# A change to a kernel

A Trainium2 kernel in raw Bass. Each change is traced through the code before it is run; then its result is given, and at the end why.

## The inputs

From the reference program:

~~~python
D_MODEL = 1024
BATCH = 1
SEQ = 256
DEPTH = 2
MEM_LEN = 256
N_EVEN = (DEPTH + 1) // 2
N_ODD = DEPTH // 2
EPS = 1e-6
NEG_BIG = -1e30
TINY = 1e-30
HGRN_HEADS = 4
HGRN_DK = 128
HGRN_DV = 128
HGRN_WIDTH = HGRN_HEADS * HGRN_DK
HGRN_CHUNK = 64
CONV_CH = D_MODEL - HGRN_WIDTH
CONV_WIDTH = 31
EVEN_IN = 4 * HGRN_WIDTH + 2 * CONV_CH
DA_HEADS = 8
DA_HEAD_DIM = 64
DA_VDIM = 2 * DA_HEAD_DIM
ODD_IN = 3 * DA_HEADS * 2 * DA_HEAD_DIM
Q_BLOCK = 128
REL_BUCKETS = 32
REL_MAX_DIST = 128
XA_HEADS = 4
XA_HEAD_DIM = D_MODEL // XA_HEADS
N_GROUPS = 4
EXPERTS_PER_GROUP = 4
N_EXPERTS = N_GROUPS * EXPERTS_PER_GROUP
TOP_K = 2
EXPERT_FF = 512
kernel_name = "hybrid_hgrn2_conv_diffattn_hmoe"
_drawn_inputs = setup_inputs
def setup_inputs(seed: int = 0) -> dict:
    key = jax.random.key(seed)
    ks = iter(jax.random.split(key, 40))
    nrm = lambda shape, scale: jax.random.normal(next(ks), shape, jnp.float32) * scale
    gain = lambda shape: 1.0 + nrm(shape, 0.05)
    D = D_MODEL
    return {
        "x": nrm((BATCH, SEQ, D), 1.0),
        "mem": nrm((BATCH, MEM_LEN, D), 1.0),
        "rel_bias": nrm((REL_BUCKETS, DA_HEADS), 0.5),
        "mem_norm_g": gain((D,)),
        "final_norm_g": gain((D,)),
        "hgrn_lb": nrm((N_EVEN, HGRN_WIDTH), 0.5),
        "norm_mix_g": gain((DEPTH, D)),
        "norm_xattn_g": gain((DEPTH, D)),
        "norm_ffn_g": gain((DEPTH, D)),
        "even_w_in": nrm((N_EVEN, D, EVEN_IN), D ** -0.5),
        "even_w_out": nrm((N_EVEN, HGRN_HEADS * HGRN_DV + CONV_CH, D), (HGRN_HEADS * HGRN_DV + CONV_CH) ** -0.5),
        "hgrn_norm_g": gain((N_EVEN, HGRN_DV)),
        "conv_dw": nrm((N_EVEN, CONV_WIDTH, CONV_CH), CONV_WIDTH ** -0.5),
        "conv_db": nrm((N_EVEN, CONV_CH), 0.02),
        "conv_ln_g": gain((N_EVEN, CONV_CH)),
        "conv_ln_b": nrm((N_EVEN, CONV_CH), 0.02),
        "odd_w_qkv": nrm((N_ODD, D, ODD_IN), D ** -0.5),
        "odd_w_out": nrm((N_ODD, DA_HEADS * DA_VDIM, D), (DA_HEADS * DA_VDIM) ** -0.5),
        "lam_q1": nrm((N_ODD, DA_HEAD_DIM), 0.1),
        "lam_k1": nrm((N_ODD, DA_HEAD_DIM), 0.1),
        "lam_q2": nrm((N_ODD, DA_HEAD_DIM), 0.1),
        "lam_k2": nrm((N_ODD, DA_HEAD_DIM), 0.1),
        "subln_g": gain((N_ODD, DA_VDIM)),
        "xa_wq": nrm((DEPTH, D, D), D ** -0.5),
        "xa_wkv": nrm((DEPTH, D, 2 * D), D ** -0.5),
        "xa_wo": nrm((DEPTH, D, D), D ** -0.5),
        "moe_w_grp": nrm((DEPTH, D, N_GROUPS), D ** -0.5),
        "moe_b_grp": nrm((DEPTH, N_GROUPS), 0.01),
        "moe_w_exp": nrm((DEPTH, D, N_EXPERTS), D ** -0.5),
        "moe_b_exp": nrm((DEPTH, N_EXPERTS), 0.01),
        "moe_w1": nrm((DEPTH, N_EXPERTS, D, EXPERT_FF), D ** -0.5),
        "moe_w3": nrm((DEPTH, N_EXPERTS, D, EXPERT_FF), D ** -0.5),
        "moe_w2": nrm((DEPTH, N_EXPERTS, EXPERT_FF, D), EXPERT_FF ** -0.5),
    }
def setup_inputs(seed=0):
    import zlib
    import numpy as np
    out = dict(_drawn_inputs(seed))
    spreads = {}
    factors = {'moe_b_grp': 3.312, 'moe_b_exp': 8.0}
    for name, (base, spread) in spreads.items():
        noise = np.random.default_rng([zlib.crc32(name.encode()), seed]).standard_normal(out[name].shape)
        drawn = base * np.exp(spread * noise) if base else spread * noise
        out[name] = __import__('jax').numpy.asarray(drawn.astype(out[name].dtype))
    for name, factor in factors.items():
        out[name] = (out[name] * factor).astype(out[name].dtype)
    return out
~~~

## The kernel

This version passes the check below. Parts that the changes do not touch are left out, as marked.

~~~python
import math
from contextlib import ExitStack
import numpy as np
import concourse.bass as bass
# ... lines 5 to 10 stand in the diff
P = 128
D, S, M = 1024, 256, 256
KD = D // P
TB = S // P
DEPTH = 2
EPS = 1e-6
# ... lines 17 to 22 stand in the diff
FF = 512
CONVW = 31
PAD = CONVW - 1
HH = 4
DH = 8
# ... lines 28 to 30 left out
RELS = 32
LEVELS = 7
LN_SPLIT = 2.0 ** 60
N_MIX0, N_MEM, N_XA0, N_FFN0, N_MIX1, N_XA1, N_FFN1, N_FINAL = range(8)
DVE_UNITS = (10, 11, 14, 15)
R_DB, R_LNG, R_LNB, R_HG, R_SUB, R_LB = 0, 4, 8, 12, 13, 14
ROWS = 18
NR = NG + NE
O_GAINS = 5 * P + NE
O_VECS = O_GAINS + 7 * KD
O_RBIAS = O_VECS + ROWS
# ... lines 42 to 45 left out
def t5_onehot():
    rel = 2 * P - 1 - np.arange(BW)
    n = np.maximum(rel, 0)
    half = RELS // 2
# ... lines 50 to 71 left out
class Own:
    def __init__(self, eng):
        self.eng, self.base, self.n, self.last = eng, {}, {}, None
    def value(self, sem):
        return self.base.get(sem.name, 0) + self.n.get(sem.name, 0)
    def inc(self, ins, sem):
        self.n[sem.name] = self.n.get(sem.name, 0) + 1
        ins.then_inc(sem, 1)
        self.last = (sem, self.value(sem))
    def wait(self, back=0):
        self.eng.wait_ge(self.last[0], self.last[1] - back)
# ... lines 83 to 88 left out
            assert self.n[s.name] == k, (s.name, self.n[s.name], k)
            self.base[s.name], self.n[s.name] = self.outer[s.name] + times * k, 0
# ... lines 91 to 98 stand in the diff
        x = sb("x", [P, TB, D])
        xs = sb("xs", [P, TB, D])
        hT = sb("hT", [P, KD, S])
        memT = sb("memT", [P, KD, M])
        kmem = sb("kmem", [P, KD, M])
        vmem = sb("vmem", [P, TB, D])
        AR = 13432
        arena = sb("arena", [P, AR])
# ... lines 107 to 110 left out
        ps = ctx.enter_context(nc.psum_tensor("ps", [P, 8, 512], F32))
# ... lines 112 to 114 left out
        gains = small[:, O_GAINS:O_VECS].rearrange("p (n k) -> p n k", k=KD)
        vecs = small[:, O_VECS:O_RBIAS]
# ... lines 117 to 126 left out
        sub = st[:, 124:125]
# ... lines 128 to 131 left out
        def carve(at, shape):
            n = int(np.prod(shape))
            assert at + n <= AR, (at, n)
            v = arena[:, at:at + n]
            if len(shape) == 2:
                return v.rearrange("p (a b) -> p a b", b=shape[1])
# ... lines 138 to 143 stand in the diff
        qh = carve(3072, [1024])
        kh = carve(4096, [1024])
        vh = carve(5120, [TB, 512])
        gh = carve(6144, [TB, 512])
        upad = carve(7168, [HH, PAD + S])
        cacc = carve(8312, [HH, S])
        Ebuf = [carve(1024, [1024]), carve(0, [1024])]
        Qt = [carve(9336, [1024]), carve(10360, [1024])]
        Kt = [carve(11384, [1024]), carve(12408, [1024])]
        scanmask = xs[:, 0, :]
        lntmp = xs[:, 1, :]
        scoresT = xs[:, 0, :].rearrange("p (a b) -> p a b", b=P)
        crossT = carve(0, [HH, P])
# ... lines 157 to 162 stand in the diff
        onehot = early[0:RELS + 1, 256 + DH:]
        t5stage = carve(11384, [BW])[0:DH, :]
        qd = carve(0, [DH, S])
        kd = carve(2048, [DH, S])
        vd = carve(4096, [TB, D])
        biasd = carve(6144, [DH, 2 * P])
        biasrev = carve(4096, [DH, 2 * P])
        sD = [carve(8192, [2, 2, S]), carve(9216, [2, 2, S])]
# ... lines 171 to 179 stand in the diff
        pturn = [carve(1792, [S]), carve(2048, [S])]
        hturn = carve(2304, [S])
# ... lines 182 to 201 left out
        def bank(b):
            return ps[:, b, :]
        def pair(pj):
            b = 2 * (pj % 2)
# ... lines 206 to 218 stand in the diff
            expert_done y_out
# ... lines 220 to 232 stand in the diff
         expert_done, y_out,
         xp, xg, xh, xH, xsil, xhid, xT, xt, xY, xy, xdone, xstep) = (q[n] for n in names)
# ... lines 235 to 253 left out
        def slot(L, u):
            return (L * LAYER_UNITS + u) % SLOTS
        def arrival(L, u):
            return 16 * ((L * LAYER_UNITS + u) // SLOTS + 1)
# ... lines 258 to 261 left out
        def wait_read(eng, L, u):
            s_, v_ = read_count(L, u)
            eng.wait_ge(s_, v_)
        def wait_source(eng, n, blk):
            if n == N_MIX0:
                eng.wait_ge(x_in, 16)
            elif n == N_MEM:
                eng.wait_ge(mem_in, 16)
            elif n in (N_XA0, N_FFN0, N_XA1, N_FFN1):
                wait_read(eng, 0 if n in (N_XA0, N_FFN0) else 1, 11 if n in (N_XA0, N_XA1) else 15)
            else:
                eng.wait_ge(x_new, (2 if n == N_MIX1 else 4) - 1 + blk)
        def norm_buffers(n):
            if n == N_MEM:
                return kmem[:, :, :].rearrange("p a b -> p (a b)").rearrange("p (b d) -> p b d", b=TB), vmem, memT
            return x, xs, hT
# ... lines 278 to 283 stand in the diff
        def _(sp):
            sp.dma_start(x[:, :, :], a["x"][0].rearrange("(b p) d -> p b d", p=P)).then_inc(x_in, 16)
            sp.wait_ge(small_in, 16)
            for L in range(DEPTH):
                for u in range(PROJ):
                    if u >= SLOTS:
                        sp.wait_ge(proj_done, L * PROJ + u - SLOTS + 1)
# ... lines 291 to 294 left out
                    sp.dma_start(ring[:, s_, :].rearrange("p (k n) -> p k n", k=KD),
                                 proj_source(L, u)).then_inc(landed[s_], 16)
                def load_expert(e, j, r):
                    s_ = slot(L, PROJ + EU * j + r)
                    if r < 2:
                        w = a["moe_w1" if r == 0 else "moe_w3"][L]
                        sp.dma_start(ring[:, s_, :],
                                     w[bass.ds(e, 1), :, :].rearrange("e (p k) f -> p (e k f)", k=KD)
                                     ).then_inc(landed[s_], 16)
                    else:
                        w = a["moe_w2"][L]
                        sp.dma_start(ring[:, s_, :].rearrange("p (c n) -> p c n", c=2),
                                     w[bass.ds(e, 1), :, :].rearrange("e (c r m) d -> r (e c) (m d)", c=2, m=2)
                                     ).then_inc(landed[s_], 16)
                for j in range(2):
                    for r in range(EU):
                        sp.wait_ge(proj_done, L * PROJ + PROJ - SLOTS + EU * j + r + 1)
# ... lines 312 to 317 left out
            for b in range(TB):
                sp.wait_ge(y_out, b + 1)
                sp.dma_start(out[0].rearrange("(b p) d -> p b d", p=P)[:, b, :], xs[:, b, :]).then_inc(out_done, 16)
# ... lines 321 to 327 stand in the diff
            own = Own(act)
            act.dma_start(small[:, :], a["small"]).then_inc(small_in, 16)
            act.dma_start(early, a["early"]).then_inc(early_in, 16)
            act.wait_ge(small_in, 16)
            act.dma_start(norm_buffers(N_MEM)[0], a["mem"][0].rearrange("(b p) d -> p b d", p=P)).then_inc(mem_in, 16)
# ... lines 333 to 335 left out
            own.wait()
            act.dma_start(bias_dram.ap(), t5stage).then_inc(t5_stored, 16)
# ... lines 338 to 342 left out
            def norm(n):
                src, dst, _ = norm_buffers(n)
                wait_source(act, n, 0)
                own.inc(s.activation(dst[:, 0, :], src[:, 0, :], ACT.Square, accum_out=ss[:, 0:1]), sq_act)
                act.wait_ge(ms_ready, n + 1)
                own.inc(s.activation(rt, ms, ACT.Sqrt), rt_ready)
# ... lines 349 to 355 stand in the diff
                    own.inc(s.activation(norm_buffers(n)[2][:, k, :], bank(4 + k // 2)[:, (k % 2) * S:(k % 2 + 1) * S],
                                         ACT.Copy, scale=gains[:, n, k:k + 1]), hT_act)
            def read_unit(L, u, dst, func=ACT.Copy):
                act.wait_ge(proj_done, L * PROJ + u + 1)
                own.inc(s.activation(dst, pair(L * PROJ + u), func), proj_read_act)
            def read_unit_T(L, u, dst, func=ACT.Copy):
                act.wait_ge(proj_done, L * PROJ + u + 1)
                own.inc(s.activation(dst, pair(L * PROJ + u).rearrange("p a (f t) -> p (a f) t", f=2), func),
                        proj_read_act)
            def flat(v):
                return v.rearrange("p (a b) -> p a b", a=2)
            def mixer0():
# ... lines 368 to 386 stand in the diff
                read_unit_T(0, 7, kmem[:, 4:8, :])
                level_exp(6)
                read_unit(0, 8, vmem[:, :, 0:512])
                level_exp(7)
                read_unit(0, 9, vmem[:, :, 512:1024])
                level_exp(8)
                act.wait_ge(o_done, 1)
# ... lines 394 to 412 stand in the diff
                else:
                    read_unit(1, u, vmem[:, :, 512 * (u - 8):512 * (u - 7)])
            def mixer1():
# ... lines 416 to 428 stand in the diff
                    act.wait_ge(dat_done, j + 1)
# ... lines 430 to 433 left out
                for j in range(DH):
# ... lines 435 to 444 left out
                    if j >= 1:
# ... lines 446 to 461 stand in the diff
                    for j in range(2):
                        own.inc(s.activation(px[:, c, j, :], bank(4 + c)[:, j * M:(j + 1) * M], ACT.Exp,
                                             bias=xmx[:, 2 * c + j:2 * c + j + 1], scale=1.0 / 16,
                                             accum_out=xsum[:, 2 * c + j:2 * c + j + 1]), xexp_ready)
                for c in range(4):
                    i, hp = c // 2, c % 2
# ... lines 468 to 477 stand in the diff
                norm_T(N_FFN0 if L == 0 else N_FFN1)
# ... lines 479 to 484 left out
                with act.Fori(0, NE // 2) as it:
                    own.enter(it, per)
                    for j in range(2):
# ... lines 488 to 493 left out
                        with act.If(x1 > x0):
                            with act.Fori(x0, x1) as X:
                                act.wait_ge(xH, X + 1)
                                s.activation(silx, bank(4)[:, 0:S], ACT.Silu).then_inc(xsil, 1)
# ... lines 498 to 503 stand in the diff
            norm_T(N_MEM)
# ... lines 505 to 520 left out
        def _(dve):
            v = nc.vector
            own = Own(dve)
            def step(ins, sem_=None):
                own.inc(ins, dve_step if sem_ is None else sem_)
# ... lines 526 to 545 left out
            def norm(n):
                src, dst, _ = norm_buffers(n)
# ... lines 548 to 550 left out
                dve.wait_ge(sq_act, n + 1)
                own.inc(v.tensor_scalar(ms, ss, 1.0 / D, EPS, ALU.mult, ALU.add), ms_ready)
# ... lines 553 to 559 stand in the diff
                    own.inc(v.tensor_scalar(norm_buffers(n)[2][:, k, :], bank(4 + k // 2)[:, (k % 2) * S:(k % 2 + 1) * S],
                                            gains[:, n, k:k + 1], None, ALU.mult), hT_dve)
                own.wait()
            def add_unit(L, u):
                h = (u % 2) * 512
                dve.wait_ge(proj_done, L * PROJ + u + 1)
# ... lines 566 to 573 left out
            def forget():
# ... lines 575 to 578 left out
                own.wait()
# ... lines 580 to 588 left out
            def mixer0():
# ... lines 590 to 593 left out
                def args(lev):
                    b0, b1, m = halves(bcum, lev)
                    e0, e1, _ = halves(Ebuf[lev % 2], lev)
# ... lines 597 to 603 left out
                def mul(lev):
                    q0_, q1_, _ = halves(Qt[lev % 2], lev)
                    k0_, k1_, _ = halves(Kt[lev % 2], lev)
                    e0, e1, _ = halves(Ebuf[lev % 2], lev)
# ... lines 608 to 613 stand in the diff
                    b_ = 4 + 2 * (lev % 2)
                    src = ps[:, b_:b_ + 2, :].rearrange("p a (n t) -> p (a n) t", t=P)
# ... lines 616 to 619 left out
                    else:
                        t_ = lntmp.rearrange("p (n t) -> p n t", t=P)
# ... lines 622 to 624 left out
                def tap():
# ... lines 626 to 637 left out
                    own.wait()
# ... lines 639 to 641 left out
                dve.wait_ge(upad_zero, 1)
                dve.wait_ge(mixc_in, 16)
# ... lines 644 to 653 stand in the diff
                    tap()
# ... lines 655 to 669 left out
                o_ = oh[:, :, :].rearrange("p b (h c) -> p (b h) c", c=P)
                step(v.tensor_tensor(o_, o_, ors[:, 0:8].unsqueeze(2).to_broadcast([P, 8, P]), ALU.mult))
                step(v.tensor_tensor(oh[:, :, :], oh[:, :, :], gh[:, :, :], ALU.mult), on_ready)
                dve.wait_ge(ct_done, 1)
                for b_ in range(TB):
                    own.inc(v.bn_stats(bn[:, 6 * b_:6 * b_ + 6], bank(4 + b_)), dve_step)
                own.wait()
                for b_ in range(TB):
                    own.inc(v.bn_aggr(mv[:, 2 * b_:2 * b_ + 2], bn[:, 6 * b_:6 * b_ + 6]), dve_step)
                own.wait()
                own.inc(v.tensor_scalar(cve, mv.rearrange("p (b t) -> p b t", t=2)[:, :, 1], EPS, None, ALU.add), cv_ready)
                dve.wait_ge(cr_ready, 1)
                step(v.reciprocal(crs, crt))
# ... lines 683 to 688 stand in the diff
                def front(j):
# ... lines 690 to 698 left out
                def back(j):
# ... lines 700 to 707 left out
                    own.wait()
# ... lines 709 to 720 left out
                own.wait()
                head_norm(od, odsq, DH, 2)
                for b_ in range(TB):
# ... lines 724 to 729 stand in the diff
                for c in range(4):
                    dve.wait_ge(xsc_done, 4 * L + c + 1)
# ... lines 732 to 735 left out
                for c in range(4):
                    dve.wait_ge(xexp_ready, 8 * L + 2 * c + 2)
# ... lines 738 to 743 stand in the diff
                n = N_FFN0 if L == 0 else N_FFN1
# ... lines 745 to 807 left out
                def at(t, b_, e):
# ... lines 809 to 862 left out
            def further(e, n):
                x0, x1 = rounds(v, e)
                with dve.If(x1 > x0):
                    with dve.Fori(x0, x1) as X:
# ... lines 867 to 869 left out
                        r_ = rank[:, :, bass.ds(e, 1)]
# ... lines 871 to 905 left out
            dve.wait_ge(fgain_in, 16)
            dve.wait_ge(xs_act, N_FINAL + 1)
# ... lines 908 to 910 left out
        def _(pe):
# ... lines 912 to 914 left out
            t.matmul(bank(4)[0:DH, 0:BW], table, onehot, start=True, stop=True).then_inc(t5_row, 1)
            def norm_T(n):
                dst = norm_buffers(n)[1]
# ... lines 918 to 925 stand in the diff
                    for b in range(TB):
                        at = (k % 2) * S + b * P
                        ins = t.transpose(bank(4 + k // 2)[:, at:at + P],
                                          dst[:, b, :].rearrange("p (r k) -> p k r", k=KD)[:, k, :], ident)
# ... lines 930 to 937 stand in the diff
                    wait_read(pe, *divmod(pj - 2, PROJ))
                pe.wait_ge(landed[slot(L, u)], arrival(L, u))
                w = ring[:, slot(L, u), :].rearrange("p (k n) -> p k n", k=KD)
                dst = pair(pj)
                if transposed:
                    for f in range(4) if part is None else (2 * part, 2 * part + 1):
                        for k in range(KD):
                            ins = t.matmul(dst[:, f // 2, (f % 2) * S:(f % 2 + 1) * S], w[:, k, f * P:(f + 1) * P],
                                           src[:, k, :], start=(k == 0), stop=(k == KD - 1))
                else:
                    for b in range(TB) if part is None else (part,):
                        for k in range(KD):
                            ins = t.matmul(dst[:, b, :], src[:, k, b * P:(b + 1) * P], w[:, k, :],
                                           start=(k == 0), stop=(k == KD - 1))
                if part != 0:
                    ins.then_inc(proj_done, 1)
            def mixer0():
                def level(lev):
# ... lines 956 to 971 left out
                    for i in range(8):
                        at = i * P
# ... lines 974 to 987 stand in the diff
                unit(0, 7, memT, True)
# ... lines 989 to 1006 left out
                pe.wait_ge(conv_done, HH)
# ... lines 1008 to 1011 left out
                ins.then_inc(ct_done, 1)
                pe.wait_ge(on_ready, 1)
                for h in range(HH):
                    for b in range(TB):
                        at = (h % 2) * S + b * P
                        ins = t.transpose(bank(6 + h // 2)[:, at:at + P], oh[:, b, h * P:(h + 1) * P], ident)
                ins.then_inc(ot_done, 1)
                pe.wait_ge(cn_ready, TB)
                for c in range(HH):
                    for b in range(TB):
                        at = (c % 2) * S + b * P
# ... lines 1023 to 1043 stand in the diff
                        pe.wait_ge(dsc_read, 2 * j)
                    for h in range(2):
# ... lines 1046 to 1054 left out
                for j in range(DH):
# ... lines 1056 to 1062 left out
                    for h in range(2):
                        for c in range(i + 1):
                            at = (h * (i + 1) + c) * P
# ... lines 1066 to 1069 left out
                    if j >= 1:
                        pe.wait_ge(do_read, j)
# ... lines 1072 to 1077 left out
                pe.wait_ge(do_read, DH)
                pe.wait_ge(on_ready, 1 + TB)
                for h in range(DH):
                    for b in range(TB):
                        at = (h % 2) * S + b * P
# ... lines 1083 to 1097 stand in the diff
                    i, hp = c // 2, c % 2
                    for j in range(2):
# ... lines 1100 to 1103 left out
                    ins.then_inc(xsc_done, 1)
                for c in range(4):
                    pe.wait_ge(xp_ready, 4 * L + c + 1)
                    for m in range(2):
                        for j in range(2):
                            at = (2 * m + j) * P
                            ins = t.transpose(bank(4 + c)[:, at:at + P], px[:, c, j, m * P:(m + 1) * P], ident)
                    ins.then_inc(xpt_done, 1)
                pe.wait_ge(xpt_read, 4 * (L + 1))
                for f in range(KD):
                    for m in range(2):
                        ins = t.matmul(bank(4 + f // 2)[:, (f % 2) * S:(f % 2 + 1) * S], vmem[:, m, f * P:(f + 1) * P],
# ... lines 1116 to 1124 stand in the diff
                wait_hT(n)
                for b in range(TB):
# ... lines 1127 to 1144 left out
                def first(j, tokens, done, start_sem=None):
# ... lines 1146 to 1163 left out
                def second(j, hidden, dst, swap, done):
                    pe.wait_ge(landed[slot(L, PROJ + EU * j + 2)], where(j, 2))
                    w = ring[:, slot(L, PROJ + EU * j + 2), :].rearrange("p (c m n) -> p c m n", c=2, m=2)
                    for c in range(2):
                        for m in range(2):
                            at = m * P + c * CAP
                            for o in range(2):
                                half = slice(64 * (o ^ swap), 64 * (o ^ swap) + 64)
# ... lines 1172 to 1193 left out
                with pe.Fori(0, NE // 2) as it:
                    for j in range(2):
# ... lines 1196 to 1213 left out
                        with pe.If(x1 > x0):
                            with pe.Fori(x0, x1) as X:
# ... lines 1216 to 1229 left out
                                for b in range(TB):
                                    for o in range(2):
                                        half = slice(64 * o, 64 * o + 64)
# ... lines 1233 to 1287 left out
~~~

## The check

Each version is built for the chip and then run in the instruction-level simulator with its race detector on. The run must end, and the outputs must be finite and agree with the reference within bounds. A version can fail by a data race, a semaphore race, a deadlock, NaN or inf, wrong values, a read of memory that it has not written, or a refusal by the build. The simulator fills memory that was never written with NaN and refuses most reads of bytes that still belong to an earlier tile.

## Change 1, to the kernel above

~~~diff
--- before.py
+++ after.py
@@ -5,6 +5,7 @@
 from concourse import mybir
 F32 = mybir.dt.float32
 I32 = mybir.dt.int32
+R32 = mybir.dt.float32r
 ALU = mybir.AluOpType
 ACT = mybir.ActivationFunctionType
 AX = mybir.AxisListType
@@ -17,6 +18,7 @@
 UNIT = 4096
 SLOTS = 6
 PROJ = 16
+PIECES = 4
 NE, NG, EPG = 16, 4, 4
 EU = 3
 CAP = 64
@@ -91,8 +93,12 @@
 def build(nc, a, out):
     ctx = ExitStack()
     with ctx:
+        offsets = {}
         def sb(name, shape, dt=F32):
+            offsets[name] = (nc.sbuf_base + 31) // 32 * 32
             return ctx.enter_context(nc.sbuf_tensor(name, shape, dt))
+        def in_place_of(name, at, shape):
+            return nc.alloc_sbuf_tensor_at(f"{name}_{at}_r", [P, *shape], R32, offset=offsets[name] + 4 * at)
         def sem(name):
             return ctx.enter_context(nc.semaphore(name))
         ring = sb("ring", [P, SLOTS, UNIT])
@@ -138,6 +144,10 @@
             if len(shape) == 3:
                 return v.rearrange("p (a b c) -> p a b c", b=shape[1], c=shape[2])
             return v
+        hThi = in_place_of("hT", 0, [KD, S])
+        hTlo = {True: in_place_of("arena", 9336, [KD, S]), False: in_place_of("xs", 0, [KD, S])}
+        pieces = {True: (in_place_of("kmem", 0, [PIECES, 512]), in_place_of("vmem", 0, [PIECES, 512])),
+                  False: (in_place_of("arena", 1024, [PIECES, 512]), in_place_of("arena", 3072, [PIECES, 512]))}
         fgate = carve(0, [1024])
         logf = carve(1024, [1024])
         bcum = carve(2048, [1024])
@@ -157,6 +167,7 @@
         oh = carve(9336, [TB, 512])
         ohsq = carve(11384, [TB, 512])
         cnorm = carve(10360, [TB, 512])
+        csilu = carve(11384, [HH, S])
         early = carve(12408, [EARLY])
         lamrow = early[:, 0:256].rearrange("p (i n) -> p i n", i=4)
         table = early[0:RELS + 1, 256:256 + DH]
@@ -171,9 +182,9 @@
         aTD = carve(10240, [2, TB, P])
         odsq = carve(10752, [TB, D])
         od = xs
-        qx = carve(0, [KD, S])
-        px = carve(2048, [4, 2, M])
-        pxT = carve(4096, [TB, 4, S])
+        qx = carve(5120, [KD, S])
+        px = carve(7168, [4, 2, M])
+        pxT = carve(9216, [TB, 4, S])
         hsel = carve(0, [KD, P])
         psel = carve(1024, [TB, P])
         pgate = [carve(1280, [TB, P]), carve(1536, [TB, P])]
@@ -206,13 +217,13 @@
             return ps[:, b:b + 2, :]
         landed = [sem(f"landed{i}") for i in range(SLOTS)]
         names = """x_in mem_in small_in mixc_in early_in t5_stored t5_in
-            fgain_in out_done proj_done proj_read_act proj_read_dve act_step dve_step upad_zero
+            fgain_in out_done piece_hi piece_lo piece_used hi_ready lo_ready qk_zero proj_done proj_read_act proj_read_dve act_step dve_step upad_zero
             t5_row t5_read t5_turned t5_ready lb_zero lb_exp lam_dot lam_exp
-            sq_act ms_ready rt_ready rs_ready xs_act xs_dve tr_done hT_act hT_dve x_new
+            sq_act ms_ready rt_ready rs_ready xs_act xs_dve tr_done cs_ready hT_act hT_dve x_new
             f_ready ln_ready k_ready conv_done arg_ready exp_ready lev_ready
             lev_done lev_read cross_done cross_read o_done o_read o_sq oms_ready ort_ready on_ready
-            ot_done ot_read ct_done cv_ready cr_ready cn_ready cb_done cb_read
-            xsc_done xmax_ready xexp_ready xp_ready xpt_done xpt_read xo_done xo_read
+            ot_done ct_done cv_ready cr_ready cn_ready cb_done
+            xsc_done xmax_ready xexp_ready xp_ready xpt_done xpt_read xo_done
             dsc_done dsc_read dmax_ready dexp_ready da_ready dat_done dat_read do_done do_read
             rl_done rexp_in rexp_ready member_ready rank_done table_ready
             psel_ready g_done hsel_ready h_done sil_ready hid_ready t_done hturn_ready pturn_ready scatter_done y_done ysb_ready
@@ -220,13 +231,13 @@
             xp xg xh xH xsil xhid xT xt xY xy xdone xstep""".split()
         q = {n: sem(n) for n in names}
         (x_in, mem_in, small_in, mixc_in, early_in, t5_stored, t5_in,
-         fgain_in, out_done, proj_done, proj_read_act, proj_read_dve, act_step, dve_step, upad_zero,
+         fgain_in, out_done, piece_hi, piece_lo, piece_used, hi_ready, lo_ready, qk_zero, proj_done, proj_read_act, proj_read_dve, act_step, dve_step, upad_zero,
          t5_row, t5_read, t5_turned, t5_ready, lb_zero, lb_exp, lam_dot, lam_exp,
-         sq_act, ms_ready, rt_ready, rs_ready, xs_act, xs_dve, tr_done, hT_act, hT_dve, x_new,
+         sq_act, ms_ready, rt_ready, rs_ready, xs_act, xs_dve, tr_done, cs_ready, hT_act, hT_dve, x_new,
          f_ready, ln_ready, k_ready, conv_done, arg_ready, exp_ready, lev_ready,
          lev_done, lev_read, cross_done, cross_read, o_done, o_read, o_sq, oms_ready, ort_ready, on_ready,
-         ot_done, ot_read, ct_done, cv_ready, cr_ready, cn_ready, cb_done, cb_read,
-         xsc_done, xmax_ready, xexp_ready, xp_ready, xpt_done, xpt_read, xo_done, xo_read,
+         ot_done, ct_done, cv_ready, cr_ready, cn_ready, cb_done,
+         xsc_done, xmax_ready, xexp_ready, xp_ready, xpt_done, xpt_read, xo_done,
          dsc_done, dsc_read, dmax_ready, dexp_ready, da_ready, dat_done, dat_read, do_done, do_read,
          rl_done, rexp_in, rexp_ready, member_ready, rank_done, table_ready,
          psel_ready, g_done, hsel_ready, h_done, sil_ready, hid_ready, t_done, hturn_ready, pturn_ready, scatter_done, y_done, ysb_ready,
@@ -278,6 +289,30 @@
         def rounds(e_, e):
             return (e_.value_load(xtab[0:1, bass.ds(e, 1)], min_val=0, max_val=64),
                     e_.value_load(xtab[0:1, bass.ds(e + 1, 1)], min_val=0, max_val=64))
+        SPLIT = [u for u in range(PROJ) if not 6 <= u < 10]
+        T_MIX, T_OUT, T_XA, T_XO = range(4)
+        def split_at(L, u):
+            return L * len(SPLIT) + SPLIT.index(u)
+        def piece(L, u, k):
+            hi, lo = pieces[u < 6]
+            return split_at(L, u) * KD + k, hi[:, k % PIECES, :], lo[:, k % PIECES, :]
+        def wait_piece_used(eng, L, u, k):
+            n, k = split_at(L, u), k - PIECES
+            if k < 0:
+                n, k = n - 1, k + KD
+            if n < 0:
+                return
+            if k == KD - 1:
+                L_, i_ = divmod(n, len(SPLIT))
+                eng.wait_ge(proj_done, L_ * PROJ + SPLIT[i_] + 1)
+            else:
+                eng.wait_ge(piece_used, n * (KD - 1) + k + 1)
+        def turn_lo(L, t_):
+            return hTlo[L == 0 and t_ == T_MIX]
+        def norm_turn(n):
+            return {N_MIX0: (0, T_MIX), N_XA0: (0, T_XA), N_MIX1: (1, T_MIX), N_XA1: (1, T_XA)}.get(n)
+        def plain_turns(n):
+            return sum(norm_turn(m) is None for m in range(n + 1))
         TAPS_BEFORE, TAPS_PER_LEVEL = 8, 3
         block = ctx.enter_context(nc.Block())
         @block.sync
@@ -321,7 +356,20 @@
             sp.wait_ge(out_done, 32)
         @block.gpsimd
         def _(pool):
-            nc.gpsimd.memset(upad[:, :, 0:PAD], 0.0).then_inc(upad_zero, 1)
+            g_ = nc.gpsimd
+            g_.memset(upad[:, :, 0:PAD], 0.0).then_inc(upad_zero, 1)
+            for L in range(DEPTH):
+                for u in SPLIT:
+                    for k in range(KD):
+                        n, hi, lo = piece(L, u, k)
+                        pool.wait_ge(piece_hi, n + 1)
+                        g_.tensor_tensor(lo, ring[:, slot(L, u), k * 512:(k + 1) * 512], hi.bitcast(F32),
+                                         ALU.subtract).then_inc(piece_lo, 1)
+                    if (L, u) == (0, 5):
+                        pool.wait_ge(t5_stored, 16)
+                        pool.wait_ge(proj_done, 6)
+                        for b_ in (*Qt, *Kt):
+                            g_.memset(b_, 0.0).then_inc(qk_zero, 1)
         @block.scalar
         def _(act):
             s = nc.scalar
@@ -349,7 +397,23 @@
                 act.wait_ge(rs_ready, n + 1)
                 ins = s.activation(dst[:, 0, :], src[:, 0, :], ACT.Copy, scale=rs[:, 0:1])
                 own.inc(ins, xs_act)
+            def split(L, u, half):
+                for k in range(4 * half, 4 * half + 4):
+                    n, hi, _ = piece(L, u, k)
+                    if k == 0:
+                        act.wait_ge(landed[slot(L, u)], arrival(L, u))
+                    wait_piece_used(act, L, u, k)
+                    own.inc(s.activation(hi, ring[:, slot(L, u), k * 512:(k + 1) * 512], ACT.Copy), piece_hi)
+            def turn_hi(src, b, scale=1.0):
+                own.inc(s.activation(hThi[:, 2 * b:2 * b + 2, :], src, ACT.Copy, scale=scale), hi_ready)
             def norm_T(n):
+                if norm_turn(n) is not None:
+                    for k in range(KD):
+                        if k % 2 == 0:
+                            act.wait_ge(tr_done, 4 * n + k // 2 + 1)
+                        own.inc(s.activation(hThi[:, k, :], bank(4 + k // 2)[:, (k % 2) * S:(k % 2 + 1) * S],
+                                             ACT.Copy, scale=gains[:, n, k:k + 1]), hi_ready if k % 2 else act_step)
+                    return
                 for k in range(4):
                     if k % 2 == 0:
                         act.wait_ge(tr_done, 4 * n + k // 2 + 1)
@@ -368,19 +432,32 @@
                 def level_exp(lev):
                     act.wait_ge(arg_ready, lev)
                     own.inc(s.activation(Ebuf[lev % 2], Ebuf[lev % 2], ACT.Exp), exp_ready)
+                act.wait_ge(tr_done, 4 * (N_MEM + 1))
+                split(0, 0, 0)
+                split(0, 0, 1)
+                split(0, 1, 0)
                 read_unit(0, 0, flat(cacc[:, :, :].rearrange("p a b -> p (a b)")), ACT.Sigmoid)
+                split(0, 1, 1)
+                split(0, 2, 0)
                 read_unit_T(0, 1, upad[:, :, PAD:])
                 constants()
+                split(0, 2, 1)
+                split(0, 3, 0)
                 read_unit(0, 2, flat(fgate), ACT.Sigmoid)
+                split(0, 3, 1)
+                split(0, 4, 0)
+                read_unit(0, 3, flat(qh), ACT.Silu)
                 act.wait_ge(f_ready, 1)
                 own.inc(s.activation(lntmp, lntmp, ACT.Ln), act_step)
                 own.inc(s.activation(logf, logf, ACT.Ln), ln_ready)
-                read_unit(0, 3, flat(qh), ACT.Silu)
+                split(0, 4, 1)
+                split(0, 5, 0)
+                read_unit(0, 4, vh[:, :, :])
+                split(0, 5, 1)
                 level_exp(1)
                 level_exp(2)
-                read_unit(0, 4, vh[:, :, :])
+                read_unit(0, 5, gh[:, :, :], ACT.Sigmoid)
                 level_exp(3)
-                read_unit(0, 5, gh[:, :, :], ACT.Sigmoid)
                 level_exp(4)
                 read_unit_T(0, 6, kmem[:, 0:4, :])
                 level_exp(5)
@@ -394,19 +471,29 @@
                 own.inc(s.activation(oh[:, :, :], ps[:, 4:6, :], ACT.Copy), o_read)
                 own.wait()
                 own.inc(s.activation(ohsq[:, :, :], oh[:, :, :], ACT.Square), o_sq)
+                split(0, 10, 0)
                 act.wait_ge(oms_ready, 1)
                 own.inc(s.activation(ort[:, 0:8], oms[:, 0:8], ACT.Sqrt), ort_ready)
                 act.wait_ge(ot_done, 1)
-                own.inc(s.activation(hT[:, 0:4, :], ps[:, 6:8, :].rearrange("p a (f t) -> p (a f) t", f=2),
-                                     ACT.Copy, scale=vecs[:, R_HG:R_HG + 1]), ot_read)
+                for b in range(2):
+                    turn_hi(bank(6 + b).rearrange("p (f t) -> p f t", f=2), b, vecs[:, R_HG:R_HG + 1])
                 act.wait_ge(cv_ready, 1)
                 own.inc(s.activation(crt, cve, ACT.Sqrt), cr_ready)
                 for c in range(HH):
                     if c % 2 == 0:
                         act.wait_ge(cb_done, c // 2 + 1)
-                    own.inc(s.activation(hT[:, 4 + c, :], bank(4 + c // 2)[:, (c % 2) * S:(c % 2 + 1) * S], ACT.Silu,
+                    own.inc(s.activation(csilu[:, c, :], bank(4 + c // 2)[:, (c % 2) * S:(c % 2 + 1) * S], ACT.Silu,
                                          bias=vecs[:, R_LNB + c:R_LNB + c + 1],
-                                         scale=vecs[:, R_LNG + c:R_LNG + c + 1]), cb_read)
+                                         scale=vecs[:, R_LNG + c:R_LNG + c + 1]), cs_ready)
+                for b in range(2):
+                    act.wait_ge(cs_ready, 2 * b + 2)
+                    turn_hi(csilu[:, 2 * b:2 * b + 2, :], 2 + b)
+                out_units(0)
+            def out_units(L):
+                split(L, 10, 1)
+                split(L, 11, 0)
+                split(L, 11, 1)
+                split(L, 12, 0)
             def read_memory(u):
                 if u < 8:
                     read_unit_T(1, u, kmem[:, 4 * (u - 6):4 * (u - 5), :])
@@ -416,13 +503,18 @@
                 act.wait_ge(t5_stored, 16)
                 act.dma_start(biasrev, bass.AP(bias_dram, 0, [[1, P], [BW, DH], [1, 2 * P]])).then_inc(t5_in, 16)
                 for u in range(4):
+                    split(1, u, 1)
+                    split(1, u + 1, 0)
                     act.wait_ge(proj_done, PROJ + u + 1)
                     dst = (qd if u < 2 else kd)[:, 4 * (u % 2):4 * (u % 2) + 4, :]
                     own.inc(s.activation(dst, pair(PROJ + u).rearrange("p a (f t) -> p (a f) t", f=2), ACT.Copy,
                                          scale=0.125 if u < 2 else 1.0), proj_read_act)
                 act.wait_ge(t5_turned, 1)
                 own.inc(s.activation(biasd, ps[:, 4:8, :].rearrange("p a (h k) -> p (a h) k", h=2), ACT.Copy), t5_ready)
+                split(1, 4, 1)
+                split(1, 5, 0)
                 read_unit(1, 4, vd[:, :, 0:512])
+                split(1, 5, 1)
                 read_unit(1, 5, vd[:, :, 512:1024])
                 def back(j):
                     hp, i = j // 2, j % 2
@@ -446,16 +538,20 @@
                         back(j - 1)
                 read_memory(9)
                 back(DH - 1)
-                own.wait()
+                split(1, 10, 0)
+                act.wait_ge(do_read, DH)
                 own.inc(s.activation(odsq, od[:, :, :], ACT.Square), o_sq)
                 act.wait_ge(oms_ready, 2)
                 own.inc(s.activation(ort, oms, ACT.Sqrt), ort_ready)
                 for b in range(4):
                     act.wait_ge(ot_done, 2 + b)
-                    own.inc(s.activation(hT[:, 2 * b:2 * b + 2, :], bank(4 + b).rearrange("p (f t) -> p f t", f=2),
-                                         ACT.Copy, scale=sub), ot_read)
+                    turn_hi(bank(4 + b).rearrange("p (f t) -> p f t", f=2), b, sub)
+                out_units(1)
             def cross_attention(L):
+                split(L, 12, 1)
+                split(L, 13, 0)
                 read_unit_T(L, 12, qx[:, 0:4, :])
+                split(L, 13, 1)
                 read_unit_T(L, 13, qx[:, 4:8, :])
                 for c in range(4):
                     act.wait_ge(xmax_ready, 4 * L + c + 1)
@@ -468,10 +564,13 @@
                     act.wait_ge(xpt_done, 4 * L + c + 1)
                     own.inc(s.activation(pxT[:, :, 2 * hp:2 * hp + 2, i * P:(i + 1) * P],
                                          bank(4 + c).rearrange("p (m h t) -> p m h t", m=2, h=2), ACT.Copy), xpt_read)
+                split(L, 14, 0)
                 for b in range(4):
                     act.wait_ge(xo_done, 4 * L + b + 1)
-                    own.inc(s.activation(hT[:, 2 * b:2 * b + 2, :], bank(4 + b).rearrange("p (f t) -> p f t", f=2),
-                                         ACT.Copy), xo_read)
+                    turn_hi(bank(4 + b).rearrange("p (f t) -> p f t", f=2), b)
+                split(L, 14, 1)
+                split(L, 15, 0)
+                split(L, 15, 1)
             def moe(L):
                 if L == DEPTH - 1:
                     act.dma_start(fgain, a["final_norm_g"].unsqueeze(0).broadcast_to([P, D])).then_inc(fgain_in, 16)
@@ -498,6 +597,8 @@
                                 act.wait_ge(xY, X + 1)
                                 s.activation(ysbx, bank(4), ACT.Copy).then_inc(xy, 1)
                     own.leave(NE // 2, per)
+                if L + 1 < DEPTH:
+                    split(L + 1, 0, 0)
             norm(N_MIX0)
             norm_T(N_MIX0)
             norm(N_MEM)
@@ -553,7 +654,23 @@
                 dve.wait_ge(rt_ready, n + 1)
                 step(v.reciprocal(rs, rt), rs_ready)
                 step(v.tensor_scalar(dst[:, 1, :], src[:, 1, :], rs[:, 1:2], None, ALU.mult), xs_dve)
+            def turn_lo_part(L, t_, b, src, gain=None, waits=True):
+                if waits:
+                    dve.wait_ge(hi_ready, 4 * (4 * L + t_) + b + 1)
+                for k in range(2):
+                    lo, hi = turn_lo(L, t_)[:, 2 * b + k, :], hThi[:, 2 * b + k, :].bitcast(F32)
+                    done = lo_ready if k else dve_step
+                    if gain is None:
+                        own.inc(v.tensor_tensor(lo, src[:, k * S:(k + 1) * S], hi, ALU.subtract), done)
+                    else:
+                        own.inc(v.scalar_tensor_tensor(out=lo, in0=src[:, k * S:(k + 1) * S], scalar=gain(k), in1=hi,
+                                                       op0=ALU.mult, op1=ALU.subtract), done)
             def norm_T(n):
+                if norm_turn(n) is not None:
+                    dve.wait_ge(tr_done, 4 * n + 4)
+                    for b in range(4):
+                        turn_lo_part(*norm_turn(n), b, bank(4 + b), lambda k: gains[:, n, 2 * b + k:2 * b + k + 1])
+                    return
                 for k in range(4, 8):
                     if k % 2 == 0:
                         dve.wait_ge(tr_done, 4 * n + k // 2 + 1)
@@ -608,6 +725,7 @@
                     dve.wait_ge(exp_ready, lev)
                     if lev == 1:
                         wait_read(dve, 0, 3)
+                        dve.wait_ge(qk_zero, 4)
                     own.inc(v.tensor_tensor(q1_, halves(qh, lev)[1], e1, ALU.mult), dve_step)
                     step(v.tensor_tensor(k0_, halves(kh, lev)[0], e0, ALU.mult), lev_ready)
                 def take(lev):
@@ -644,10 +762,6 @@
                 for _ in range(TAPS_BEFORE):
                     tap()
                 forget()
-                dve.wait_ge(t5_stored, 16)
-                for b_ in (*Qt, *Kt):
-                    own.inc(v.memset(b_, 0.0), dve_step)
-                own.wait()
                 args(1)
                 args(2)
                 for _ in range(TAPS_BEFORE):
@@ -683,6 +797,10 @@
                 for b_ in range(TB):
                     own.inc(v.tensor_scalar(cnorm[:, b_, :], bank(4 + b_), mv[:, 2 * b_:2 * b_ + 1], crs[:, b_:b_ + 1],
                                             ALU.subtract, ALU.mult), cn_ready)
+                for b_ in range(2):
+                    turn_lo_part(0, T_OUT, b_, bank(6 + b_), lambda k: vecs[:, R_HG:R_HG + 1])
+                for b_ in range(2):
+                    turn_lo_part(0, T_OUT, 2 + b_, csilu[:, 2 * b_:2 * b_ + 2, :].rearrange("p a b -> p (a b)"))
                 add_unit(0, 10)
                 add_unit(0, 11)
             def mixer1():
@@ -724,6 +842,9 @@
                     o_ = od[:, b_, :].rearrange("p (h c) -> p h c", c=P)
                     own.inc(v.tensor_tensor(o_, o_, ors[:, 8 * b_:8 * b_ + 8].unsqueeze(2).to_broadcast([P, 8, P]),
                                             ALU.mult), on_ready)
+                dve.wait_ge(ot_done, 5)
+                for b_ in range(4):
+                    turn_lo_part(1, T_OUT, b_, bank(4 + b_), lambda k: sub)
                 add_unit(1, 10)
                 add_unit(1, 11)
             def cross_attention(L):
@@ -738,6 +859,8 @@
                     step(v.reciprocal(xrc[:, 2 * c:2 * c + 2], xsum[:, 2 * c:2 * c + 2]))
                     own.inc(v.tensor_tensor(px[:, c, :, :], px[:, c, :, :],
                                             xrc[:, 2 * c:2 * c + 2].unsqueeze(2).to_broadcast([P, 2, M]), ALU.mult), xp_ready)
+                for b_ in range(4):
+                    turn_lo_part(L, T_XO, b_, bank(4 + b_))
                 add_unit(L, 14)
                 add_unit(L, 15)
             def moe(L):
@@ -918,8 +1041,7 @@
                 if n == N_MIX0:
                     pe.wait_ge(t5_read, 1)
                 if n == N_MEM:
-                    pe.wait_ge(hT_act, 4 * n)
-                    pe.wait_ge(hT_dve, 4 * n)
+                    pe.wait_ge(lo_ready, 4)
                 pe.wait_ge(xs_act, n + 1)
                 pe.wait_ge(xs_dve, n + 1)
                 for k in range(KD):
@@ -930,8 +1052,28 @@
                     if k % 2 == 1:
                         ins.then_inc(tr_done, 1)
             def wait_hT(n):
-                pe.wait_ge(hT_act, 4 * (n + 1))
-                pe.wait_ge(hT_dve, 4 * (n + 1))
+                pe.wait_ge(hT_act, 4 * plain_turns(n))
+                pe.wait_ge(hT_dve, 4 * plain_turns(n))
+            def split_unit(L, u, t_, transposed, first=False):
+                pj = L * PROJ + u
+                if pj >= 2:
+                    wait_read(pe, *divmod(pj - 2, PROJ))
+                dst = pair(pj)
+                h_lo = turn_lo(L, t_)
+                for k in range(KD):
+                    n, w_hi, w_lo = piece(L, u, k)
+                    if first and k % 2 == 0:
+                        pe.wait_ge(lo_ready, 4 * (4 * L + t_) + k // 2 + 1)
+                    pe.wait_ge(piece_lo, n + 1)
+                    for i, (w, h) in enumerate(((w_hi, hThi), (w_hi, h_lo), (w_lo, hThi))):
+                        for f in range(4 if transposed else 2):
+                            if transposed:
+                                o_, l_, r_ = dst[:, f // 2, (f % 2) * S:(f % 2 + 1) * S], w[:, f * P:(f + 1) * P], h[:, k, :]
+                            else:
+                                o_, l_, r_ = dst[:, f, :], h[:, k, f * P:(f + 1) * P], w
+                            ins = t.matmul(o_, l_, r_, start=(k == 0 and i == 0 and not (transposed and f % 2)),
+                                           stop=(k == KD - 1 and i == 2), skip_group_check=True)
+                    ins.then_inc(piece_used if k < KD - 1 else proj_done, 1)
             def unit(L, u, src, transposed, part=None):
                 pj = L * PROJ + u
                 if pj >= 2:
@@ -974,14 +1116,13 @@
                         ins = t.matmul(bank(4 + 2 * (lev % 2) + i // 4)[:, (i % 4) * P:(i % 4 + 1) * P],
                                        kk[:, at:at + P], qq[:, at:at + P], start=True, stop=True)
                     ins.then_inc(lev_done, 1)
-                wait_hT(N_MIX0)
                 for u in range(4):
-                    unit(0, u, hT, True)
+                    split_unit(0, u, T_MIX, True, u == 0)
                 wait_hT(N_MEM)
+                split_unit(0, 4, T_MIX, False)
                 level(0)
-                unit(0, 4, hT, False)
+                split_unit(0, 5, T_MIX, False)
                 level(1)
-                unit(0, 5, hT, False)
                 level(2)
                 unit(0, 6, memT, True)
                 level(3)
@@ -1023,21 +1164,18 @@
                         ins = t.transpose(bank(4 + c // 2)[:, at:at + P], cnorm[:, b, c * P:(c + 1) * P], ident)
                     if c % 2 == 1:
                         ins.then_inc(cb_done, 1)
-                pe.wait_ge(ot_read, 1)
-                pe.wait_ge(cb_read, HH)
-                unit(0, 10, hT, False)
-                unit(0, 11, hT, False)
+                split_unit(0, 10, T_OUT, False, True)
+                split_unit(0, 11, T_OUT, False)
             def mixer1():
-                wait_hT(N_MIX1)
                 for u in range(4):
-                    unit(1, u, hT, True)
+                    split_unit(1, u, T_MIX, True, u == 0)
                 pe.wait_ge(t5_in, 16)
                 for h in range(DH):
                     ins = t.matmul(bank(4 + h // 2)[:, (h % 2) * S:(h % 2 + 1) * S], anti, biasrev[:, h, :],
                                    start=True, stop=True)
                 ins.then_inc(t5_turned, 1)
-                unit(1, 4, hT, False)
-                unit(1, 5, hT, False)
+                split_unit(1, 4, T_MIX, False)
+                split_unit(1, 5, T_MIX, False)
                 def scores(j):
                     hp, i = j // 2, j % 2
                     if j >= 1:
@@ -1083,15 +1221,13 @@
                         ins = t.transpose(bank(4 + h // 2)[:, at:at + P], od[:, b, h * P:(h + 1) * P], ident)
                     if h % 2 == 1:
                         ins.then_inc(ot_done, 1)
-                pe.wait_ge(ot_read, 5)
-                unit(1, 10, hT, False)
-                unit(1, 11, hT, False)
+                split_unit(1, 10, T_OUT, False, True)
+                split_unit(1, 11, T_OUT, False)
             def cross_attention(L):
                 n = N_XA0 if L == 0 else N_XA1
                 norm_T(n)
-                wait_hT(n)
-                unit(L, 12, hT, True)
-                unit(L, 13, hT, True)
+                split_unit(L, 12, T_XA, True, True)
+                split_unit(L, 13, T_XA, True)
                 wait_read(pe, L, 9)
                 wait_read(pe, L, 13)
                 for c in range(4):
@@ -1116,9 +1252,8 @@
                                        pxT[:, m, f // 2, :], start=(m == 0), stop=(m == 1))
                     if f % 2 == 1:
                         ins.then_inc(xo_done, 1)
-                pe.wait_ge(xo_read, 4 * (L + 1))
-                unit(L, 14, hT, False)
-                unit(L, 15, hT, False)
+                split_unit(L, 14, T_XO, False, True)
+                split_unit(L, 15, T_XO, False)
             def moe(L):
                 n = N_FFN0 if L == 0 else N_FFN1
                 norm_T(n)
~~~

### Trace

1. The hunks in order.
   - `R32` and `PIECES = 4` are added.
   - `in_place_of` allocates float32r tensors over hT, xs, kmem, vmem and arena.
   - `csilu` sits at arena 11384.
   - `qx`, `px`, `pxT` move to 5120, 7168, 9216.
   - New semaphores: `piece_hi`, `piece_lo`, `piece_used`, `hi_ready`, `lo_ready`, `qk_zero`, `cs_ready`. The old `ot_read`, `cb_read`, `xo_read` go.
   - Pool computes the low weight pieces and zeroes Qt/Kt. ACT gets `split` and `turn_hi`, DVE gets `turn_lo_part`.
   - PE gets `split_unit` with three products per k for units 0-5 and 10-15. `wait_hT` counts only plain turns.

2. Overlay sizes. `[PIECES, 512]` is 2048 elements, equal to kmem `[KD, M]` and vmem `[TB, D]`. The arena pieces span 1024..3072 and 3072..5120. `hTlo` spans 9336..11384, or all 2048 elements of xs. Offsets such as 4*9336 = 37344 are multiples of 32, and SBUF does not grow. The offset comes from `nc.sbuf_base` rounded up to 32. That this equals the allocator's choice rests on the builder.

3. Piece counts. Each unit gives seven `piece_used` and one `proj_done`. For n=0, k=4 the wait is `piece_used >= 1`. For n=1, k=0, k becomes 4 of n=0, so 5. For n=1, k=3 it becomes k=7, so `proj_done >= 1`. For L=1, u=0, k=0, n=12 becomes n=11, k=4, so 82 of 84. Those are exactly the prior users of slot k%4. The last trip, (1,15) k=7, has n=23 and waits 23*7+4 = 165; PE reaches that at its k=3. Pool waits `piece_hi n+1`, so it inherits the wait.

4. Are ring reads by ACT and Pool finished before SP reloads a slot? PE waits `piece_lo, n + 1` for every k before `proj_done`, Pool waits `piece_hi`, and SP waits `proj_done`. The chain covers both readers and replaces the dropped `landed` wait on PE.

5. PSUM flags. Transposed, k=0, i=0: f=0 starts its bank, f=1 does not, f=2 starts the next bank, f=3 does not. The Trainium skill's PSUM page says a start clears the bits of the whole bank in the written quadrants, and a write without it overwrites where bits are clear. Thus f=1 overwrites, and later products accumulate. Non-transposed, each f owns a bank and starts it. No start recurs within a unit.

6. Turn counts. `hi_ready` and `lo_ready` each rise 4 per turn, with index 4L+t: MIX 0, OUT 1, XA 2, XO 3. `norm_T` raises `hi_ready` on odd k only, and T_OUT in layer 0 gives 2 from banks 6, 7 and 2 from csilu. `plain_turns` gives 1, 2, 3 for N_MEM, FFN0, FFN1, matching 4, 8, 12 increments. DVE reads bank 4+b only after ACT's `hi_ready` for that bank, so no bank is shared. N_MEM's transposes wait `lo_ready, 4`. The later writers of banks 4-7 in MIX1 and XA follow the four first-unit `lo_ready` waits.

7. Is kmem free when layer 0 pieces begin? It is the N_MEM source, and vmem is the normalised destination. ACT waits `tr_done, 4 * (N_MEM + 1)` = 8, which follows `xs_act`, `xs_dve` and all transposes. `read_unit_T(0, 6, kmem...)` follows `proj_done` 7, past the PE reads of units 0-5. In layer 1, `split(L + 1, 0, 0)` follows ACT's own `xo_done` waits, so the PE reads of kmem and vmem are over.

8. xs as low part. XA and MIX1 write it after `tr_done 4n+4`, when every transpose has read it. T_OUT in layer 1 writes over od after `ot_done, 5`, and 1+4 increments exist. T_XO follows `xo_done` through `hi_ready`, behind units 12 and 13 on PE. In layer 0, scoresT was read before `ct_done`. The next norm's Square waits for unit 15 or 11 to be read.

9. Zeroing of Qt/Kt moved to Pool. Qt holds the layer 0 low part, so `pool.wait_ge(proj_done, 6)` is needed and present. t5stage under Kt[0] is guarded by `t5_stored`. Kt[1] lies over `early`, whose lamrow DVE presumably reads. `proj_done` 6 implies that unit 3 was read by ACT, which follows `constants()`. Whether that waits for `lam_dot` is in omitted lines. DVE waits `qk_zero, 4` at level 1, so zeroing precedes the products.

10. Deadlock there? DVE's mul(1) needs `qk_zero`, hence unit 5. PE runs unit 4, level(0), unit 5, then level(1). ACT issues `split(0, 5, 1)` before `level_exp(1)`. Its k=4 needs PE's k=0 of unit 5, behind level(0), whose inputs come from read 3 and, through DVE, read 2. No loop appears in the printed lines. Units 0-3: `split(0,2,1)` needs unit 2 k=0, which needs read 0, already issued. `split(0,3,1)` needs read 1, `split(0,4,1)` needs read 2, and `split(0,5,1)` needs read 3. All stand earlier on ACT.

11. Remaining deadlock candidates. `out_units` stands after the turns, so `split(L,10,1)` can meet PE's k=0. `split(L,12,1)` follows the XA turn, and `split(L,13,1)` needs only read 11, on DVE. `split(L,14,1)` follows the four `turn_hi`. In mixer1, `split(1,4,1)` follows the t5 bias copy and reads 0-3, and `split(1,5,1)` needs read 3.

12. Arena pieces against vd. `split(1, 10, 0)` precedes `act.wait_ge(do_read, DH)`, while Pool's lo k=2,3 land at 4096..5120, inside vd. Can the last value product on PE still read vd? The old code had only `own.wait()` between `back(DH - 1)` and the Square of od, so ACT itself writes od in `back`. That write must follow the PE product, so the split is behind it on ACT. Lines 430-433 are omitted, but this inference closes the race.

13. Arena pieces in layer 0 start after `o_done`, over logf, bcum, qh, kh, whose level users feed that product. With qx from 5120, cross attention stays clear of pieces ending at 5120. qx, px, pxT touch end to start. csilu ends at 12408 over ohsq, read before `oms_ready`. ACT waits `cs_ready` before rereading csilu.

14. Operands. Pool touches SBUF only. DVE's scalar_tensor_tensor has one PSUM input and one SBUF input. Every float32r operand is written through its R32 view by ACT, DVE or Pool. hi·hi + hi·lo + lo·hi drops only lo·lo, and the low part uses the same gain as the high part, so values stay near fp32.

15. Weighing. No certain fault is found. The riskiest new access is Pool's write of low pieces over vd, closed by ACT's od copy inside `back`. Next is Pool's memset over `early`, closed through `proj_done` 6 and the read of unit 3, with part of the chain unseen. The forecast is a pass, with a data race as the main alternative.

Verdict before the run: it passes the check (chance of passing: 80 in 100).

### Result

The version passed the check.

## Why change 1 passed

A near version failed with a data race:

~~~text
RaceCondition: Single-core race (core 0)
WRITE(vmem_0_r_53) without proper synchronization with prior op READ(vmem) which is PE instruction #26, but this WRITE is only synchronized with PE instructions through #25.
Prior Instruction I-3086 :  PE Matmult out=[dt.float32@ps_set+3072:[[4096, 128], [1, 128]]] in=[dt.float32@small_set:[[1090, 128], [1, 128]], dt.float32@vmem_set+4:[[2048, 128], [8, 128]]] start_tensor_calc=True stop_tensor_calc=True is_transpose=True tile_size=(128, 128) tile_position=(0, 0) 
[cut]
~~~

From that version to this one:

~~~diff
--- before.py
+++ after.py
@@ -433,4 +433,5 @@
                     act.wait_ge(arg_ready, lev)
                     own.inc(s.activation(Ebuf[lev % 2], Ebuf[lev % 2], ACT.Exp), exp_ready)
+                act.wait_ge(tr_done, 4 * (N_MEM + 1))
                 split(0, 0, 0)
                 split(0, 0, 1)
~~~

The place most open to failure is the first low piece. `pieces[True]` puts `piece_lo` data over vmem, which `norm_buffers(N_MEM)` gives as the destination that PE transposes into memT.

ACT's own `norm_T(N_MEM)` handles only `for k in range(4)`. Its last wait is `tr_done` at 4*1 + 2//2 + 1 = 6, which covers the transposes of k = 0 to 3. DVE waits for the rest, but Pool waits only for `piece_hi` from ACT. Without a further wait, Pool's `g_.tensor_tensor(lo, ...)` can write while PE still reads k = 4 to 7.

The near version's message shows this edge. The unsynchronised read is a transpose of `vmem_set+4`, so k = 4, into `ps_set+3072`, so bank 6. The write is `vmem_0_r_53`, ordered only through PE instruction #25, one before #26. The message does not name the writer's engine; the code makes it Pool.

The single added line, `act.wait_ge(tr_done, 4 * (N_MEM + 1))`, waits for 8, all eight k. Pool inherits it through `pool.wait_ge(piece_hi, n + 1)`. kmem, the source, was already safe, since PE waits `xs_act` and `xs_dve` before transposing. The rule, that a write must be ordered after every earlier read, comes from the message and the wait counts in the code.

On a chip. No chip run of this version is shown, and a pass in the simulator leaves that open.

The trace in hindsight. The forecast was right, and step 7 decided it: it names vmem as the normalised destination and closes it with `tr_done` 8. Step 3 is false where it says "Those are exactly the prior users of slot k%4". At (0, 10), (1, 0) and (1, 10) the buffers switch, so for (1, 0), k = 0 the 82 refers to an arena slot, while the write goes to kmem. PE order covers the older kmem pieces; other tenants need their own guards.

Steps 9, 10 and 12 leaned on left-out lines, and step 2 on the builder's placement. The pass settles these doubts for the simulator only. Step 15 ranked vd as riskiest, while the near run failed at vmem.

To carry over. When a new engine writes over a buffer whose readers are spread over several counts of one semaphore, check that its chain of waits reaches the last count, not just the half that the signalling engine needed for its own work.
